# A change to a kernel

A Trainium2 kernel in raw Bass. Each change is traced through the code before it is run; then its result is given, and at the end why.

## The inputs

From the reference program:

~~~python
D_MODEL = 1024
BATCH = 1
SEQ = 512
DEPTH = 2
SSM_WIDTH = D_MODEL // 4
MLSTM_WIDTH = D_MODEL // 4
NSA_WIDTH = D_MODEL // 2
D_MIX = SSM_WIDTH + MLSTM_WIDTH + NSA_WIDTH
SSM_GROUP = 16
SSM_GROUPS = SSM_WIDTH // SSM_GROUP
SSM_STATE = 64
DT_MIN = 1e-3
DT_MAX = 1e-1
MLSTM_HEADS = 4
MLSTM_HEAD_DIM = MLSTM_WIDTH // MLSTM_HEADS
MLSTM_CHUNK = 128
MLSTM_CONV = 4
NSA_HEAD_DIM = 64
NSA_HEADS = NSA_WIDTH // NSA_HEAD_DIM
NSA_KV_GROUPS = 2
NSA_KV_WIDTH = NSA_KV_GROUPS * NSA_HEAD_DIM
CMP_BLOCK = 32
CMP_STRIDE = 16
CMP_HIDDEN = 256
SEL_BLOCK = 64
SEL_TOPN = 8
WINDOW = 256
Q_BLOCK = 128
FORCE_SCORE = 1e4
NEG_INF = -1e30
ROPE_THETA = 500000.0
ROPE_DIMS = NSA_HEAD_DIM // 4
D_FF = 4 * D_MODEL
EPS = 1e-6
D_IN = SSM_WIDTH + 4 * MLSTM_WIDTH + 2 * MLSTM_HEADS + NSA_WIDTH + 6 * NSA_KV_WIDTH + 3 * NSA_HEADS
kernel_name = 'hybrid_s5_mlstm_nsa_sandwich'
F32 = jnp.float32
~~~

The reference program's inputs, by name, type and shape:

~~~text
x: float32 [1, 512, 1024]
positions: int32 [1, 512]
ln_mix_pre: float32 [2, 1024]
ln_mix_post: float32 [2, 1024]
ln_mlp_pre: float32 [2, 1024]
ln_mlp_post: float32 [2, 1024]
w_in: float32 [2, 1024, 2592]
w_out: float32 [2, 1024, 1024]
ssm_lambda_re: float32 [2, 16, 64]
ssm_lambda_im: float32 [2, 16, 64]
ssm_b_re: float32 [2, 16, 64, 16]
ssm_b_im: float32 [2, 16, 64, 16]
ssm_c_re: float32 [2, 16, 16, 64]
ssm_c_im: float32 [2, 16, 16, 64]
ssm_d: float32 [2, 256]
ssm_log_dt: float32 [2, 16]
ssm_w_glu: float32 [2, 256, 256]
mlstm_conv: float32 [2, 4, 512]
mlstm_b_i: float32 [2, 4]
mlstm_b_f: float32 [2, 4]
cmp_pe_k: float32 [2, 32, 64]
cmp_w1_k: float32 [2, 2048, 256]
cmp_w2_k: float32 [2, 256, 64]
cmp_pe_v: float32 [2, 32, 64]
cmp_w1_v: float32 [2, 2048, 256]
cmp_w2_v: float32 [2, 256, 64]
gn_ssm: float32 [2, 256]
gn_mlstm: float32 [2, 256]
gn_nsa: float32 [2, 512]
mlp_w1: float32 [2, 1024, 4096]
mlp_w2: float32 [2, 4096, 1024]
~~~

## The kernel

This version passes the check below. Parts that the changes do not touch are left out, as marked.

~~~python
from contextlib import ExitStack
import concourse.bass as bass
from concourse import mybir
F32 = mybir.dt.float32
F32R = mybir.dt.float32r
I32 = mybir.dt.int32
ALU = mybir.AluOpType
ACT = mybir.ActivationFunctionType
AX = mybir.AxisListType.X
P = 128
DEPTH, D, T = 2, 1024, 512
NT = T // P
KD = D // P
SSM, MLS, NSA = D // 4, D // 4, D // 2
NG, GH, NP_ = 16, 16, 64
NJ = NG * NP_ // P
L = P
MH, HD, KCONV = 4, 64, 4
NH, NGR = NSA // HD, 2
R = NH // NGR
CB, CS_, CHID = 32, 16, 256
NCMP = T // CS_ - CB // CS_ + 1
WIN = 256
FF = 4 * D
EPS = 1e-6
NEG = -2.0 ** 99
THETA, ROT = 500000.0, HD // 8
D_IN = SSM + 4 * MLS + 2 * MH + NSA + 6 * NGR * HD + 3 * NH
ZF = SSM + 2 * MLS
ZT = D_IN - ZF
ZV, ZO, ZI, ZFG, ZQ = 0, MLS, 2 * MLS, 2 * MLS + MH, 2 * MLS + 2 * MH
ZKC = ZQ + NSA
GW = NGR * HD
ZVC, ZKS, ZVS, ZKW, ZVW = (ZKC + n * GW for n in range(1, 6))
ZG = ZKC + 6 * GW
R_PRE, R_MLP, R_GN, R_D, R_CONV = 0, 8, 16, 24, 26
R_PEK, R_PEV = R_CONV + 4 * KCONV, R_CONV + 4 * KCONV + CB // 2
R_LR = R_PEV + CB // 2
R_LI = R_LR + NJ
R_DT = 96
NROW = R_DT + NJ
TWO_PI = 6.283185307179586
# ... lines 43 to 45 left out
ROUND = 1.5 * 2.0 ** 23
ROUND13 = 1.5 * 2.0 ** 10
PI_IN = 3.1415925
NRAW, NSPLIT = 6, 4
(S_DT, S_X, S_MAG, S_TH, S_R, S_ABS, S_SIN, S_COS, S_ARE, S_AIM, S_DEN, S_RDEN, S_E, S_GRE, S_GIM, S_RHI, S_RLO,
 S_IRE, S_IIM, S_T0, S_T1, S_T2, S_T3) = range(23)
N_PARAMS = 9
COMPRESSED, SELECTED, WINDOW = range(3)
def key_tiles(i):
    return ([(SELECTED, n) for n in range(i + 1)] + [(WINDOW, n) for n in range(max(0, i - WIN // P), i + 1)]
            + [(COMPRESSED, 0)])
def reduce_angle(dve, link, out, angle, whole):
    link(dve.tensor_scalar(whole, angle, 1.0 / TWO_PI, ROUND, ALU.mult, ALU.add))
    link(dve.tensor_scalar(whole, whole, ROUND, None, ALU.subtract))
    for c in (C1, C2, C3):
        link(dve.scalar_tensor_tensor(out, whole, -c, angle, ALU.mult, ALU.add))
        angle = out
    link(dve.tensor_scalar(out, out, PI_IN, -PI_IN, ALU.min, ALU.max))
def absolute(dve, out, x):
    return dve.scalar_tensor_tensor(out, x, -1.0, x, ALU.mult, ALU.max)
def low(dve, g, fl, fh, sq_t, s):
    dve.wait_ge(s["f_hi"], g + 1)
    dve.tensor_tensor(fl[:, g % 16], sq_t[:, g % 2], fh[:, g % 16].bitcast(F32), ALU.subtract).then_inc(s["f_lo"], 1)
def weight_units(t, layer):
    units = []
    cols = [(0, 512), (512, ZF)] + [(ZF + a, min(ZF + a + 512, D_IN)) for a in range(0, ZT, 512)]
    for a, b in cols:
        for k in range(KD):
            units.append((t["w_in"][layer, k * P:(k + 1) * P, a:b], "split", b - a))
    for name in ("cmp_w1_k", "cmp_w1_v"):
# ... lines 76 to 78 left out
    for half in range(2):
        for k in range(KD):
            units.append((t["w_out"][layer, k * P:(k + 1) * P, half * 512:half * 512 + 512], "split", 512))
    for part in range(2):
        for c in range(4):
            for k in range(KD):
                a = part * FF // 2 + c * 512
                units.append((t["mlp_w1"][layer, k * P:(k + 1) * P, a:a + 512], "split", 512))
# ... lines 87 to 91 left out
def build(nc, t, out):
    ctx = ExitStack()
    with ctx:
        at = [nc.sbuf_base]
        place = {}
        def over(name, shape, under, dt=F32):
            return nc.alloc_sbuf_tensor_at(name, shape, dt, offset=place[under])
        def sb(name, shape, dt=F32):
            place[name] = at[0]
            size = 4
            for n in shape[1:]:
                size *= n
            size = (size + 31) // 32 * 32
            tensor = nc.alloc_sbuf_tensor_at(name, shape, dt, offset=at[0])
            at[0] += size
            return tensor
        at[0] = (at[0] + 31) // 32 * 32
        h = sb("h", [P, NT, D])
        xh = sb("xh", [P, KD, T], F32R)
        xl = sb("xl", [P, KD, T], F32R)
        raw = sb("raw", [P, NRAW, 512])
        wh = sb("wh", [P, NSPLIT, 512], F32R)
# ... lines 114 to 144 left out
        w2c = sb("w2c", [P, 2, 2, HD])
        bnat = sb("bnat", [P, 2, NJ, GH])
        cnat = sb("cnat", [P, 2, 2, NP_])
        stat = sb("stat", [P, 4, NT])
        small = sb("small", [P, 24, NJ])
        shared = at[0]
        z = sb("z", [P, NT, ZT])
# ... lines 152 to 154 left out
        work = at[0]
        vr = sb("vr", [P, NJ, T])
        vi = over("vi", [P, NJ, T], "fbuf")
        ctab = sb("ctab", [P, NJ, L + 1])
        stab = sb("stab", [P, NJ, L + 1])
        bd = sb("bd", [P, 2, NJ, 32])
        bT = sb("bT", [P, 4, P], F32R)
        bTl = over("bTl", [P, 4, P], "bd", F32R)
# ... lines 163 to 169 left out
        at[0] = work
        tang = sb("tang", [P, NJ, L + 1])
        tnum = sb("tnum", [P, NJ, L + 1])
        assert at[0] <= work + NJ * T * 4
        tred = over("tred", [P, NJ, L + 1], "fbuf")
        at[0] = work
        qk = sb("qk", [P, 4, T])
# ... lines 177 to 225 left out
        ps = [ctx.enter_context(nc.psum_tensor(f"ps{n}", [P, 512], F32)) for n in range(8)]
        def sems(text):
            made = {name: ctx.enter_context(nc.semaphore(name)) for name in text.split()}
            numbers = [x.num for x in made.values()]
            assert numbers == list(range(numbers[0], numbers[0] + len(numbers)))
            return made, range(numbers[0], numbers[0] + len(numbers))
        once, _ = sems("x_landed rows_landed rows_ready rows_turned x_squared pool_made rope_ready rope_trig setup_steps stored")
        s, layer_sems = sems("""
# ... lines 234 to 245 left out
        def chain(engine, semaphore):
            count = [0]
            def link(instruction):
                count[0] += 1
                instruction.then_inc(semaphore, 1)
                engine.wait_ge(semaphore, count[0])
            return link
# ... lines 253 to 256 left out
        with nc.Block() as block:
            @block.sync
            def _(sp):
# ... lines 260 to 276 left out
                for one in range(DEPTH):
                    conv = t["mlstm_conv"][one].rearrange("k (c p) -> (k c) p", p=P)
                    sp.dma_start(prow[R_CONV:R_CONV + conv.shape[0], one, :], conv).then_inc(once["rows_landed"], 16)
                sp.dma_start(dt8[R_DT:R_DT + NJ, :, :], t["ssm_log_dt"].rearrange("l (j g) -> j l g", g=2),
                             allow_slow_non_contiguous=True).then_inc(once["rows_landed"], 16)
                sp.wait_ge(once["x_landed"], 32)
# ... lines 283 to 285 left out
                def keep_where(tile, pattern, base, mult, fill, op=ALU.is_ge):
                    link(pool.affine_select(out=tile, in_=tile, pattern=pattern, base=base,
                                            channel_multiplier=mult, compare_op=op, fill=fill))
# ... lines 289 to 315 left out
            N_POOL = 14 + 2 + ROT + 17 + 1
            @block.vector
            def _(dve):
# ... lines 319 to 322 left out
                    link(dve.tensor_reduce(par[:, parity:parity + 1], bones[:, GH * parity:P:2 * GH], AX, ALU.add))
                link(dve.tensor_scalar(par[:, 0:2], par[:, 0:2], float(GH), None, ALU.mult))
                link(dve.tensor_scalar(par[:, 2:4], par[:, 0:2], -1.0, None, ALU.mult))
                link(dve.tensor_copy(identr[:], ident[:]))
                link(dve.tensor_scalar(onesr[:], ident[:], 0.0, 1.0, ALU.mult, ALU.add))
                link(dve.tensor_copy(wmaskT[:], wmaskT_f[:]))
                link(dve.tensor_copy(cmaskT[:], cmaskT_f[:]))
                dve.wait_ge(once["x_landed"], 32)
                link(dve.tensor_copy(posf[:], posi[:]))
                link(dve.tensor_tensor(sinr[:], posf[:].unsqueeze(2).to_broadcast([P, NT, ROT]),
                                       small[:, 0:1, :].to_broadcast([P, NT, ROT]), ALU.mult))
                reduce_angle(dve, link, sinr[:], sinr[:], cosr[:])
                absolute(dve, cosr[:], sinr[:]).then_inc(once["rope_ready"], 1)
                dve.wait_ge(once["rows_landed"], 16 * (11 + DEPTH))
                dve.tensor_copy(prow[R_DT:R_DT + NJ, :, :].rearrange("j l (g p) -> j l g p", g=2),
                                dt8[R_DT:R_DT + NJ, :, :].unsqueeze(3).to_broadcast([NJ, DEPTH, 2, NP_])).then_inc(
                    once["rows_ready"], 1)
                dve.wait_ge(once["rows_turned"], 1)
                link(dve.tensor_copy(pcols[:], ps[7][:, 0:DEPTH * NROW].rearrange("p (l n) -> p l n", l=DEPTH)))
            @block.tensor
            def _(pe):
                pe.wait_ge(once["rows_ready"], 1)
                for one in range(DEPTH):
                    last = pe.transpose(ps[7][:, one * NROW:(one + 1) * NROW], prow[:, one], ident[0:NROW, 0:NROW])
                last.then_inc(once["rows_turned"], 1)
            @block.scalar
            def _(act):
                act.wait_ge(once["rope_ready"], 1)
                act.activation(cosr[:], cosr[:], ACT.Sin, bias=consts[:, 0:1], scale=-1.0).then_inc(once["rope_trig"], 1)
                act.activation(sinr[:], sinr[:], ACT.Sin).then_inc(once["rope_trig"], 1)
                act.wait_ge(once["rope_trig"], 2)
                act.wait_ge(once["x_landed"], 32)
                for i in range(NT):
                    act.activation(junk[:], h[:, i], ACT.Square, accum_out=stat[:, 0, i:i + 1]).then_inc(once["x_squared"], 1)
                    act.wait_ge(once["x_squared"], i + 1)
        with nc.Fori(0, DEPTH) as layer:
            with nc.Block() as block:
                units, widths = weight_units(t, layer)
                splits = [n for n, unit in enumerate(units) if unit[1] == "split"]
                wholes = [n for n, unit in enumerate(units) if unit[1] == "whole"]
                order = {n: k for kind in (splits, wholes) for k, n in enumerate(kind)}
                N_SPLIT = len(splits)
                def unit_tile(n, ring=None):
                    return raw[:, n % NRAW, 0:units[n][2]]
                def landed(engine, n):
                    engine.wait_ge(raw_landed[n % NRAW], 16 * (n // NRAW + 1))
                blocks = []
                first = 0
                for n, width in enumerate(widths):
                    blocks.append((first, KD, n < 2, width))
                    first += KD
                for part in (("out",), ("up", "down"), ("up", "down")):
                    for what in part:
                        for _ in range(4 if what == "up" else 2):
                            deep = FF // 2 // P if what == "down" else KD
                            blocks.append((first, deep, what == "up", 512))
                            first += deep
                assert first == N_SPLIT
                B_IN, B_OUT = 0, 6
                in_banks = [4, 2, 4, 4, 4, 4]
                B_UP, B_DOWN = (8, 14), (12, 18)
                N_IN = 6 * KD
                tile_of = [NT - 1 - v // NGR for v in range(NT * NGR)]
                att = [(v, kind, n) for v in range(NT * NGR) for kind, n in key_tiles(tile_of[v])]
                att_end = [sum(x[0] <= v for x in att) for v in range(NT * NGR)]
                LAG = 3
                begin = [0] + att_end[:-1]
                pace = (begin[-1] - 3) / (R * (NT * NGR - 1) - 1)
                maxima_after, diagonals_after = {}, {}
                for head in range(R * (NT * NGR - 1)):
                    n = int(head * pace)
                    v, r = 1 + head // R, head % R
                    maxima_after.setdefault(n, []).append((v, r))
                    if r == R - 1:
                        assert n <= begin[v] - 2
                        diagonals_after.setdefault(max(n, begin[v - 1]), []).append(v)
                N_VA = 4 + 1 + 2 * NT + 2
                @block.sync
                def _(sp):
                    def load(tile, src, slow=False, landed="params_landed"):
                        params.append(sp.dma_start(tile, src, allow_slow_non_contiguous=slow).then_inc(s[landed], 16))
                    def load_unit(n):
                        src, kind, width = units[n]
                        tile = unit_tile(n)
                        if kind == "whole":
                            tile = tile.rearrange("p (j c) -> p j c", j=2)
                        sp.dma_start(tile, src).then_inc(raw_landed[n % NRAW], 16)
                    params = []
                    for n in range(NRAW):
                        load_unit(n)
                    load(bnat[:, 0], t["ssm_b_re"][layer].rearrange("(j g) p h -> (g p) j h", g=2))
                    load(bnat[:, 1], t["ssm_b_im"][layer].rearrange("(j g) p h -> (g p) j h", g=2))
                    load(cnat[:, 0], t["ssm_c_re"][layer].rearrange("(c g) h p -> (g h) c p", c=2))
                    load(cnat[:, 1], t["ssm_c_im"][layer].rearrange("(c g) h p -> (g h) c p", c=2))
                    load(gateb[:, 0:1], t["mlstm_b_i"][layer].unsqueeze(1), True)
                    load(gateb[:, 1:2], t["mlstm_b_f"][layer].unsqueeze(1), True)
                    load(wglu[:], t["ssm_w_glu"][layer].rearrange("(c p) n -> p c n", p=P))
                    load(w2c[:, 0], t["cmp_w2_k"][layer].rearrange("(c p) n -> p c n", p=P))
                    load(w2c[:, 1], t["cmp_w2_v"][layer].rearrange("(c p) n -> p c n", p=P))
                    assert len(params) == N_PARAMS
                    for n in range(NRAW, len(units)):
                        before = n - NRAW
                        sp.wait_ge(s["w_lo" if units[before][1] == "split" else "whole_used"], order[before] + 1)
                        if n == N_IN:
                            sp.wait_ge(s["s5_bu"], NJ)
                            for a, gains in enumerate(("ln_mix_post", "ln_mlp_post")):
                                sp.dma_start(gpost[:, a], t[gains][layer].partition_broadcast(P)).then_inc(s["gains_landed"], 16)
                        load_unit(n)
                @block.gpsimd
                def _(pool):
                    def split_low(k):
                        pool.wait_ge(s["w_hi"], k + 1)
                        n = splits[k]
                        width = units[n][2]
                        pool.tensor_tensor(wl[:, k % NSPLIT, 0:width], unit_tile(n), wh[:, k % NSPLIT, 0:width].bitcast(F32),
                                           ALU.subtract).then_inc(s["w_lo"], 1)
                    pool.memset(qkr[:, :, 0:KCONV - 1], 0.0).then_inc(s["m_pad"], 1)
                    for k in range(N_IN):
                        split_low(k)
                    pool.wait_ge(s["s5_ypre"], 2)
                    conv_link = chain(pool, s["conv_steps"])
                    for n in range(2, 4):
                        for k in range(KCONV):
                            tap = pcol[:, R_CONV + 4 * k + n:R_CONV + 4 * k + n + 1].to_broadcast([P, T])
                            into = ctmp[:] if k else qk[:, n]
                            conv_link(pool.tensor_tensor(into, qkr[:, n, k:k + T], tap, ALU.mult))
                            if k:
                                last = pool.tensor_tensor(qk[:, n], qk[:, n], ctmp[:], ALU.add)
                                if k < KCONV - 1:
                                    conv_link(last)
                        last.then_inc(s["m_conv_k"], 1)
# ... lines 454 to 475 left out
                    def diagonals(v):
                        slot = v % 2
                        pool.wait_ge(s["n_max"], R * (v + 1))
                        if v >= 2:
                            pool.wait_ge(s["n_shifted"], att_end[v - 2])
                        for kind in (COMPRESSED, WINDOW):
                            shift = am[:, v % 4].rearrange("p (r k) -> p k r", k=3)[:, kind].unsqueeze(2)
                            pool.tensor_tensor(diag[:, slot, kind], nident[:].unsqueeze(1).to_broadcast([P, R, P]),
                                               shift.to_broadcast([P, R, P]), ALU.mult).then_inc(s["n_diag_rest"], 1)
                    def summed(v):
                        i, g = tile_of[v], v % NGR
                        to = ytok[:, i, MLS + g * R * HD:MLS + (g + 1) * R * HD].rearrange("p (r d) -> p r d", r=R)
                        pool.wait_ge(s["n_o"], v + 1)
                        pool.tensor_tensor(to, prod[:, v % 2, :, 0], prod[:, v % 2, :, 1], ALU.add).then_inc(s["n_y"], 1)
                        pool.wait_ge(s["n_y"], 2 * v + 1)
                        pool.tensor_tensor(to, to, prod[:, v % 2, :, 2], ALU.add).then_inc(s["n_y"], 1)
                    for k in range(N_IN, N_IN + NSPLIT - 1):
                        split_low(k)
                    diagonals(0)
                    for n in range(len(att) + LAG):
                        if n - LAG + 1 in att_end:
                            summed(att_end.index(n - LAG + 1))
                        for v in diagonals_after.get(n, ()):
                            diagonals(v)
# ... lines 500 to 509 left out
                def _(act):
                    link = chain(act, s["act_steps"])
                    def split_high(k):
                        n = splits[k]
                        width = units[n][2]
                        landed(act, n)
                        if k >= NSPLIT:
                            act.wait_ge(s["w_used"], k - NSPLIT + 1)
                        act.activation(wh[:, k % NSPLIT, 0:width], unit_tile(n), ACT.Copy).then_inc(s["w_hi"], 1)
# ... lines 519 to 532 left out
                    def product_done(engine, b):
                        engine.wait_ge(s["w_used"], blocks[b][0] + blocks[b][1])
                    squared = [0]
                    def square(src, into, squares=junk):
                        if squared[0]:
                            act.wait_ge(s["ssq"], squared[0])
                        act.activation(squares[:, 0:src.shape[-1]], src, ACT.Square, accum_out=into).then_inc(s["ssq"], 1)
                        squared[0] += 1
                    def root(n):
                        act.wait_ge(s["msq"], n + 1)
                        act.activation(stat[:, 2, :], stat[:, 1, :], ACT.Sqrt).then_inc(s["rms"], 1)
                    def stream_squares(before):
                        for i in range(NT):
                            act.wait_ge(s["h_new"], before + i + 1)
                            square(h[:, i], stat[:, 0, i:i + 1])
                    def turned_high(first, gains, count0):
                        for k in range(KD):
                            act.wait_ge(s["turned"], first + k + 1)
                            act.activation(xh[:, k], ps[k][:], ACT.Identity, scale=pcol[:, gains + k:gains + k + 1]).then_inc(
                                s["x_hi"], 1)
# ... lines 553 to 567 left out
                    def take_half(b):
                        product_done(act, b)
                        for i in range(NT):
                            last = act.activation(fbuf[:, i, 512 * (b % 2):512 * (b % 2) + 512], ps[4 * (b % 2) + i][:], ACT.Copy)
                        last.then_inc(s["evacuated"], 1)
                    def s5_dt():
                        act.activation(small[:, S_DT], pcol[:, R_DT:R_DT + NJ], ACT.Exp).then_inc(s["s5_dt"], 1)
                    def s5_trig():
                        act.wait_ge(s["s5_ang"], 1)
                        act.activation(small[:, S_MAG], small[:, S_X], ACT.Exp)
                        act.activation(small[:, S_SIN], small[:, S_R], ACT.Sin)
                        act.activation(small[:, S_COS], small[:, S_ABS], ACT.Sin, bias=consts[:, 0:1], scale=-1.0).then_inc(
                            s["s5_trig"], 1)
                    def s5_tables():
                        act.wait_ge(s["s5_phase"], 2)
                        act.activation(stab[:], tred[:], ACT.Sin).then_inc(s["s5_table"], 1)
                        act.activation(ctab[:], tang[:], ACT.Sin, bias=consts[:, 0:1], scale=-1.0).then_inc(s["s5_table"], 1)
                    root(0)
                    for k in range(NSPLIT - 1):
                        split_high(k)
                    act.wait_ge(s["cols_ready"], 1)
                    turned_high(0, R_PRE, 0)
                    s5_dt()
                    splits_for(range(B_IN, B_OUT), take_in, {6: s5_trig, 12: s5_tables}, done=NSPLIT - 1)
                    for n in range(2):
                        act.wait_ge(s["s5_ypre"], n + 1)
                        act.activation(tmp[:, 2 + n], tmp[:, n], ACT.Gelu_apprx_tanh).then_inc(s["s5_gelu"], 1)
                    for n in range(2):
                        act.wait_ge(s["s5_glu"], n + 1)
                        act.activation(tmp[:, n], ps[6 + n][:], ACT.Sigmoid).then_inc(s["s5_sig"], 1)
                    for n in range(2):
                        act.wait_ge(s["s5_ms"], n + 1)
                        act.activation(tmp[:, n], ps[4 + n][:], ACT.Sqrt, bias=consts[:, 1:2]).then_inc(s["s5_rt"], 1)
                    act.wait_ge(s["m_fx"], 1)
                    link(act.activation(rows[:, 6], rows[:, 6], ACT.Exp, scale=-1.0))
                    act.activation(rows[:, 6], rows[:, 6], ACT.Ln, bias=1.0).then_inc(s["m_ln"], 1)
                    act.wait_ge(s["m_rows"], 1)
                    act.activation(rows[:, 5:8], rows[:, 5:8], ACT.Exp).then_inc(s["m_exp"], 1)
                    for n in range(4):
                        act.wait_ge(s["whole_used"], len(wholes))
                        act.activation(hg[:, n], ps[6][:, n * NGR * NCMP:(n + 1) * NGR * NCMP], ACT.Gelu_apprx_tanh).then_inc(s["n_hid"], 1)
                    for n in range(4):
                        act.wait_ge(s["m_conv" if n < 2 else "m_conv_k"], n % 2 + 1)
                        act.activation(qk[:, n], qk[:, n], ACT.Silu).then_inc(s["m_qk"], 1)
                    act.wait_ge(s["s5_done"], 2)
                    act.activation(so[:], z[:, :, ZO:ZO + MLS], ACT.Sigmoid).then_inc(s["m_so"], 1)
                    act.activation(gate[:], z[:, :, ZG:ZG + 3 * NH], ACT.Sigmoid).then_inc(s["n_gate"], 1)
                    for head in range(MH):
                        act.wait_ge(s["m_arg"], head + 1)
                        act.activation(wT[:, head], wT[:, head], ACT.Exp).then_inc(s["m_w"], 1)
                    act.wait_ge(s["n_rope"], 2)
                    for i in range(NT):
                        act.activation(qa[:, i].rearrange("p r g d -> p g r d"),
                                       z[:, i, ZQ:ZQ + NSA].rearrange("p (g r d) -> p g r d", g=NGR, r=R),
                                       ACT.Copy).then_inc(s["n_qa"], 1)
                    for r in range(R):
                        act.wait_ge(s["n_qT"], r + 1)
                        act.activation(qh[:, r], ps[r][:], ACT.Copy).then_inc(s["n_q"], 1)
                    for n in range(2):
                        act.wait_ge(s["n_kT"], n + 3)
                        act.wait_ge(s["n_va"], 1)
                        for g in range(NGR):
                            rows_ = slice(g * HD, (g + 1) * HD)
                            last = act.activation(ksh[rows_, n, g], ps[5 + n][rows_, :], ACT.Copy)
                        last.then_inc(s["n_kh"], 1)
                    act.wait_ge(s["n_kcT"], 1)
                    act.wait_ge(s["n_va"], N_VA - 1)
                    for g in range(NGR):
                        rows_ = slice(g * HD, (g + 1) * HD)
                        last = act.activation(kch[rows_, g, 0:NCMP], ps[7][rows_, 0:NCMP], ACT.Copy)
                    last.then_inc(s["n_kch"], 1)
                    def head_squares(v):
                        act.wait_ge(s["n_y"], 2 * (v + 1))
                        act.activation(gsq[:, tile_of[v]], ytok[:, tile_of[v]], ACT.Square).then_inc(s["g_sq"], 1)
                    for k in range(N_IN, N_IN + NSPLIT - 1):
                        split_high(k)
                    for n in range(len(att)):
                        act.wait_ge(s["n_shifted"], n + 1)
                        if n >= 4:
                            act.wait_ge(s["n_av"], n - 3)
                        act.activation(pT[:, n % 4], ps[2 + n % 4][:].rearrange("p (r q) -> p r q", r=R), ACT.Exp,
                                       scale=HD ** -0.5).then_inc(s["n_exp"], 1)
                        if n - LAG - 2 in att_end[1:-1:NGR]:
                            head_squares(att_end.index(n - LAG - 2))
                    head_squares(NT * NGR - 1)
                    act.wait_ge(s["g_ms"], 1)
                    act.activation(gst[:, 1], gst[:, 0], ACT.Sqrt).then_inc(s["g_rt"], 1)
                    for k in range(2):
                        act.activation(xh[:, k], su[:, k], ACT.Copy).then_inc(s["x_hi"], 1)
                    for k in range(2, KD):
                        act.wait_ge(s["turned"], KD + k - 1)
                        act.activation(xh[:, k], ps[k][:], ACT.Identity, scale=pcol[:, R_GN + k:R_GN + k + 1]).then_inc(
                            s["x_hi"], 1)
                    def take_out(b):
                        product_done(act, b)
                        half = b - B_OUT
                        for i in range(NT):
                            square(ps[4 * (b % 2) + i][:], stat[:, 3 * half, i:i + 1], junkz)
                        if half == 1:
                            root(1)
                            stream_squares(0)
                            root(2)
                            turned_high(2 * KD - 2, R_MLP, 0)
                    def take_down(b):
                        half = b - B_DOWN[1]
                        for i in range(NT):
                            act.wait_ge(s["f_sum"], NT * half + i + 1)
                            square(fbuf[:, i, 512 * half:512 * half + 512], stat[:, 3 * half, i:i + 1])
                        if half == 1:
                            root(3)
                    def take_up(part):
                        def take(b):
                            product_done(act, b)
                            for n in range(4):
                                f = 4 * (b - B_UP[part]) + n
                                g = 16 * part + f
                                if g >= 2:
                                    act.wait_ge(s["f_sq"], g - 1)
                                act.activation(act_t[:, g % 2], ps[4 * (b % 2) + n][:], ACT.Relu).then_inc(s["f_relu"], 1)
                                if g >= 1 and f >= 1:
                                    high(g - 1)
                            if b == B_UP[part] + 3:
                                high(16 * part + 15)
                        return take
                    def high(g):
                        act.wait_ge(s["f_sq"], g + 1)
                        if g == 16:
                            product_done(act, B_DOWN[0] + 1)
                        act.activation(fh[:, g % 16], sq_t[:, g % 2], ACT.Copy).then_inc(s["f_hi"], 1)
                    def take(b):
                        if b < B_UP[0]:
                            take_out(b)
                        elif b < B_DOWN[0]:
                            take_up(0)(b)
                        elif b < B_UP[1]:
                            take_half(b)
                        elif b < B_DOWN[1]:
                            take_up(1)(b)
                        else:
                            take_down(b)
                    splits_for(range(B_OUT, len(blocks)), take, done=NSPLIT - 1)
                    stream_squares(NT)
                    act.wait_ge(s["ssq"], squared[0])
                @block.vector
                def _(dve):
                    link = chain(dve, s["dve_steps"])
                    def tt(out_, a, b, op):
                        return dve.tensor_tensor(out_, a, b, op)
                    SQUARES = (0, 2 * NT, 3 * NT, 5 * NT)
                    def root_mean(n):
                        if n:
                            dve.wait_ge(s["ssq"], SQUARES[n])
                        if n % 2:
                            link(tt(stat[:, 0, :], stat[:, 0, :], stat[:, 3, :], ALU.add))
                        dve.tensor_scalar(stat[:, 1, :], stat[:, 0, :], 1.0 / D, EPS, ALU.mult, ALU.add).then_inc(s["msq"], 1)
                        dve.wait_ge(s["rms"], n + 1)
                        link(dve.reciprocal(stat[:, 1, :], stat[:, 2, :]))
                    def pre_norm(n):
                        root_mean(n)
                        for i in range(NT):
                            dve.tensor_scalar(fbuf[:, i], h[:, i], stat[:, 1, i:i + 1], None, ALU.mult).then_inc(s["normed"], 1)
                    def turned_low(first, gains):
                        for k in range(KD):
                            dve.wait_ge(s["x_hi"], first + k + 1)
                            dve.scalar_tensor_tensor(xl[:, k], ps[k][:], pcol[:, gains + k:gains + k + 1], xh[:, k].bitcast(F32),
                                                     ALU.mult, ALU.subtract).then_inc(s["x_lo"], 1)
                    def post_norm(n, which):
                        root_mean(n)
                        for i in range(NT):
                            if which:
                                dve.wait_ge(s["f_gain"], NT + i + 1)
                            dve.scalar_tensor_tensor(h[:, i], fbuf[:, i], stat[:, 1, i:i + 1], h[:, i], ALU.mult,
                                                     ALU.add).then_inc(s["h_new"], 1)
                    def sm_(n):
                        return small[:, n]
# ... lines 743 to 745 left out
                    turned_low(0, R_PRE)
                    lr, li = pcol[:, R_LR:R_LR + NJ], pcol[:, R_LI:R_LI + NJ]
                    dve.wait_ge(s["s5_dt"], 1)
                    link(tt(sm_(S_X), lr, sm_(S_DT), ALU.mult))
# ... lines 750 to 754 left out
                    link(tt(sm_(S_RLO), sm_(S_R), sm_(S_RHI), ALU.subtract))
                    table = [P, NJ, L + 1]
                    stepb = steps[:].unsqueeze(1).to_broadcast(table)
                    link(tt(tang[:], sm_(S_RHI).unsqueeze(2).to_broadcast(table), stepb, ALU.mult))
# ... lines 759 to 778 left out
                    link(dve.memset(bd[:], 0.0))
                    wide = [P, NJ, GH]
                    gre, gim = (sm_(n).unsqueeze(2).to_broadcast(wide) for n in (S_GRE, S_GIM))
                    t0 = tmp[:, 0, 0:NJ * GH].rearrange("p (j c) -> p j c", j=NJ)
                    t1 = tmp[:, 1, 0:NJ * GH].rearrange("p (j c) -> p j c", j=NJ)
                    for part, (a, b), op in ((0, (0, 1), ALU.add), (1, (1, 0), ALU.subtract)):
                        link(tt(t0, gre, bnat[:, a], ALU.mult))
# ... lines 786 to 808 left out
                    def by_chunk(ap):
                        return ap.rearrange("p (c l) -> p c l", c=NT)
                    def cos_sin(j):
                        return (ctab[:, j, 0:L].unsqueeze(1).to_broadcast(chunked),
                                stab[:, j, 0:L].unsqueeze(1).to_broadcast(chunked))
                    for j in range(NJ):
                        cos_, sin_ = cos_sin(j)
                        dve.wait_ge(s["s5_bu"], j + 1)
# ... lines 817 to 825 left out
                    for c in range(NT):
                        for j in range(NJ):
                            decay = sm_(S_MAG)[:, j:j + 1].to_broadcast([P, L])
                            for v, start in ((vr, S_IRE), (vi, S_IIM)):
# ... lines 830 to 833 left out
                        if c < NT - 1:
# ... lines 835 to 840 left out
                            link(tt(sm_(S_IIM), sm_(S_T2), sm_(S_T3), ALU.add))
                    for j in range(NJ):
                        cos_, sin_ = cos_sin(j)
                        re_, im_ = by_chunk(vr[:, j]), by_chunk(vi[:, j])
# ... lines 845 to 850 left out
                        dve.wait_ge(s["s5_x"], j + 1)
                    dve.wait_ge(s["s5_x"], NJ)
                    def rope(x, heads):
                        shape = [P, NT, heads, ROT]
                        size = NT * heads * ROT
                        ts = [rtmp[:, n, 0:size].rearrange("p (i a c) -> p i a c", i=NT, a=heads) for n in range(4)]
                        cos_, sin_ = (v[:].unsqueeze(2).to_broadcast(shape) for v in (cosr, sinr))
                        x1, x2 = x[:, :, :, 0:ROT], x[:, :, :, ROT:2 * ROT]
                        tt(ts[0], x1, cos_, ALU.mult)
                        tt(ts[1], x2, sin_, ALU.mult)
                        tt(ts[2], x2, cos_, ALU.mult)
                        link(tt(ts[3], x1, sin_, ALU.mult))
                        tt(x1, ts[0], ts[1], ALU.subtract)
                        return tt(x2, ts[2], ts[3], ALU.add)
# ... lines 865 to 1006 left out
                    def diagonals(v):
                        slot = v % 2
                        if v >= 2:
                            dve.wait_ge(s["n_shifted"], att_end[v - 2])
                        dve.wait_ge(s["n_max"], R * (v + 1))
                        shift = am[:, v % 4].rearrange("p (r k) -> p k r", k=3)[:, SELECTED].unsqueeze(2)
                        tt(diag[:, slot, SELECTED], nident[:].unsqueeze(1).to_broadcast([P, R, P]),
                           shift.to_broadcast([P, R, P]), ALU.mult).then_inc(s["n_diag"], 1)
                    def gated(v):
                        i, g, slot = tile_of[v], v % NGR, v % 2
                        dve.wait_ge(s["n_av"], att_end[v])
                        if v >= 2:
                            dve.wait_ge(s["n_y"], 2 * (v - 1))
# ... lines 1020 to 1035 left out
                    diagonals(0)
                    for n in range(len(att) + LAG):
                        if n - LAG + 1 in att_end:
                            gated(att_end.index(n - LAG + 1))
                        for v, r in maxima_after.get(n, ()):
                            maxima(v, r)
# ... lines 1042 to 1054 left out
                    for k in range(2):
                        dve.wait_ge(s["x_hi"], KD + k + 1)
                        tt(xl[:, k], su[:, k], xh[:, k].bitcast(F32), ALU.subtract).then_inc(s["x_lo"], 1)
                    for k in range(2, KD):
                        dve.wait_ge(s["x_hi"], KD + k + 1)
                        dve.scalar_tensor_tensor(xl[:, k], ps[k][:], pcol[:, R_GN + k:R_GN + k + 1], xh[:, k].bitcast(F32),
                                                 ALU.mult, ALU.subtract).then_inc(s["x_lo"], 1)
# ... lines 1062 to 1071 left out
                    pre_norm(2)
                    turned_low(2 * KD, R_MLP)
                    for part in range(2):
                        for g in range(16 * part, 16 * part + 16):
# ... lines 1076 to 1092 left out
                def _(pe):
                    def product(b, inputs=None, between=()):
                        first, deep, on_features, width = blocks[b]
                        group = 4 * (b % 2) if b >= B_OUT else 0
                        between = dict(between)
                        def bank_free(k, n):
                            if 0 < b < B_OUT and k == 0:
                                pe.wait_ge(s["bank_out"], sum(in_banks[:b - 1]) + min(n, in_banks[b - 1] - 1) + 1)
                        def bank_done(k, n, last):
                            if b < B_OUT and k == deep - 1 and n < in_banks[b] - 1:
                                last.then_inc(s["bank_done"], 1)
                        hi, lo = (fh, fl) if b in (B_DOWN[0], B_DOWN[0] + 1, B_DOWN[1], B_DOWN[1] + 1) else (xh, xl)
                        for k in range(deep):
                            unit = first + k
                            slot = unit % NSPLIT
                            pe.wait_ge(s["w_lo"], unit + 1)
                            if inputs:
                                pe.wait_ge(s[inputs[0]], inputs[1] + max(k + 1, inputs[2]))
                            if on_features:
                                for n in range(width // P):
                                    cols = slice(n * P, (n + 1) * P)
                                    bank_free(k, n)
                                    for m, (w, x) in enumerate(((wh, hi), (wh, lo), (wl, hi))):
                                        last = pe.matmul(ps[group + n][:], w[:, slot, cols], x[:, k], start=k == 0 and m == 0,
                                                         stop=k == deep - 1 and m == 2)
                                    bank_done(k, n, last)
                            else:
                                for i in range(NT):
                                    rows_ = slice(i * P, (i + 1) * P)
                                    bank_free(k, i)
                                    for m, (x, w) in enumerate(((hi, wh), (hi, wl), (lo, wh))):
                                        last = pe.matmul(ps[group + i][:, 0:width], x[:, k, rows_], w[:, slot, 0:width],
                                                         start=k == 0 and m == 0, stop=k == deep - 1 and m == 2)
                                    bank_done(k, i, last)
                            last.then_inc(s["w_used"], 1)
                            if k in between:
                                between[k]()
                    def turn(src, bank, count, ready, before, order=range(NT)):
                        for n, i in enumerate(order):
                            pe.wait_ge(s[ready], before + n + 1)
                            for k in range(count):
                                last = pe.transpose(ps[bank + k][:, i * P:(i + 1) * P], src[:, i, k * P:(k + 1) * P], ident[:])
                                if n == NT - 1:
                                    last.then_inc(s["turned"], 1)
                    turn(fbuf, 0, KD, "normed", 0)
                    def s5_turn():
                        pe.wait_ge(s["x_lo"], KD)
                        pe.wait_ge(s["s5_nat"], 1)
                        for n in range(4):
                            last = pe.transpose(ps[4][:, n * P:(n + 1) * P],
                                                bd[:, n // 2, 4 * (n % 2):4 * (n % 2) + 4].rearrange("p j c -> p (j c)"),
                                                ident[:])
                        last.then_inc(s["s5_natT"], 1)
                        for n in range(4):
                            last = pe.transpose(ps[5][:, n * P:(n + 1) * P], cb[:, n // 2, n % 2], ident[:])
                        last.then_inc(s["s5_natT"], 1)
                    def s5_input(j):
                        def run():
                            if j == 0:
                                pe.wait_ge(s["s5_mats"], 1)
                            if j >= 2:
                                pe.wait_ge(s["s5_rot"], j - 1)
                            rows_ = slice(32 * (j % 4), 32 * (j % 4) + 32)
                            for part in range(2):
                                mat = slice(2 * part + j // 4, 2 * part + j // 4 + 1)
                                for m, (w, x) in enumerate(((bT, suh), (bT, sul), (bTl, suh))):
                                    last = pe.matmul(ps[4 + 2 * (j % 2) + part][:], w[rows_, mat.start], x[rows_, j // 4],
                                                     start=m == 0, stop=m == 2)
                            last.then_inc(s["s5_bu"], 1)
                        return run
                    s5_steps = {2 * KD - 1: s5_turn}
                    s5_steps.update({2 * KD + 1 + j: s5_input(j) for j in range(NJ)})
                    for b in range(B_OUT):
                        product(b, ("x_lo", 0, 4) if b == 0 else None,
                                {k - b * KD: step for k, step in s5_steps.items() if k // KD == b})
                    for n in range(2):
                        for q in range(4):
                            rows_ = slice(32 * q, 32 * q + 32)
                            pe.wait_ge(s["s5_x"], 4 * n + q + 1)
                            for part, v in enumerate((vr, vi)):
                                last = pe.matmul(ps[4 + n][rows_, :], cT[:, part, n, rows_], v[:, 4 * n + q], start=part == 0,
                                                 stop=part == 1)
                        last.then_inc(s["s5_y"], 1)
                    pe.wait_ge(s["bank_out"], sum(in_banks))
                    for n, a in enumerate((ZI, ZFG)):
                        for i in range(NT):
                            last = pe.transpose(ps[n][0:MH, i * P:(i + 1) * P], z[:, i, a:a + MH], ident[:])
                    last.then_inc(s["m_gateT"], 1)
                    def keys_turned(bank, a):
                        for i in range(NT):
                            last = pe.transpose(ps[bank][:, i * P:(i + 1) * P], z[:, i, a:a + GW], ident[:])
                        last.then_inc(s["n_kT"], 1)
                    pe.wait_ge(s["n_rope"], 1)
                    keys_turned(2, ZKC)
                    keys_turned(3, ZVC)
                    pe.wait_ge(s["s5_gelu"], 2)
                    for m in range(2):
                        for c in range(2):
                            last = pe.matmul(ps[6 + m][:], wglu[:, c, m * P:(m + 1) * P], tmp[:, 2 + c], start=c == 0, stop=c == 1)
                        last.then_inc(s["s5_glu"], 1)
                    for m in range(2):
                        pe.wait_ge(s["s5_sq"], m + 1)
                        pe.matmul(ps[4 + m][:], bones[:], tmp[:, m], start=True, stop=True).then_inc(s["s5_ms"], 1)
                    pe.wait_ge(s["s5_sig"], 2)
                    pe.wait_ge(s["n_flat"], 2)
                    for k, n in enumerate(wholes):
                        kv, j0 = k // (len(wholes) // 2), 2 * (k % (len(wholes) // 2))
                        pe.wait_ge(raw_landed[n % NRAW], 16 * (n // NRAW + 1))
                        for jj in range(2):
                            for c in range(2):
                                col = (2 * kv + c) * NGR * NCMP
                                last = pe.matmul(ps[6][:, col:col + NGR * NCMP],
                                                 raw[:, n % NRAW, jj * CHID + c * P:jj * CHID + (c + 1) * P],
                                                 flat[:, kv, j0 + jj].rearrange("p g n -> p (g n)"),
                                                 start=k == 0 and jj == 0 and c == 0, stop=j0 + jj == CB // 2 - 1,
                                                 skip_group_check=True)
                        last.then_inc(s["whole_used"], 1)
                    pe.wait_ge(s["m_exp"], 1)
                    for a, row in enumerate((0, 5, 6, 7)):
                        for c in range(NT):
                            col = (a * NT + c) * MH
                            pe.transpose(ps[2][:, col:col + MH], rows[:, row, c * L:(c + 1) * L], ident[0:MH, 0:MH])
                    for a in range(2):
                        last = pe.matmul(ps[3][:, a * NT:(a + 1) * NT], sel2[:, a], rows[:, 5, L - 1:T:L], start=True, stop=True)
                    last.then_inc(s["m_colT"], 1)
                    pe.wait_ge(s["s5_rt"], 2)
                    pe.wait_ge(s["n_hid"], 4)
                    for head in range(MH):
                        pe.matmul(ps[4 + head][:], sel[:, head], rows[:, 4], start=True, stop=True).then_inc(s["m_bc"], 1)
                    pe.wait_ge(s["m_qk"], 4)
                    for n in range(2):
                        for c in range(NT):
                            last = pe.transpose(ps[n][:, c * L:(c + 1) * L], qk[:, 2 + n, c * L:(c + 1) * L], ident[:])
                        last.then_inc(s["m_kT"], 1)
                    for head in range(MH):
                        pe.wait_ge(s["m_arg"], head + 1)
                        rows_ = slice(HD * (head % 2), HD * (head % 2) + HD)
# ... lines 1230 to 1278 left out
                    def scores(v, r):
                        i, g = tile_of[v], v % NGR
                        n_win = min(i + 1, WIN // P + 1)
                        bank = 0 if v else 2 * r
                        if v:
                            pe.wait_ge(s["n_max"], R * v + r)
                        q = qh[:, r, i * P:(i + 1) * P]
                        pe.matmul(ps[bank][:, 0:(i + 1) * P], q, ksh[:, 0, g, 0:(i + 1) * P], start=True, stop=True)
                        pe.matmul(ps[bank + 1][:, 0:n_win * P], q, ksh[:, 1, g, (i + 1 - n_win) * P:(i + 1) * P], start=True,
                                  stop=True)
                        pe.matmul(ps[bank + 1][:, 384:384 + 32], q, kch[:, g, 0:32], start=True, stop=True).then_inc(
                            s["n_score"], 1)
                    def shifted(n):
                        v, kind, tile = att[n]
                        i, g, slot = tile_of[v], v % NGR, v % 2
                        cols = slice(tile * P, (tile + 1) * P)
# ... lines 1295 to 1320 left out
                    def values(n):
                        v, kind, tile = att[n]
                        g = v % NGR
                        pe.wait_ge(s["n_exp"], n + 1)
                        first = n == 0 or att[n - 1][0] != v
                        if first and v:
                            pe.wait_ge(s["n_o"], v)
                        final = n + 1 == att_end[v]
                        val = vca[:, g] if kind == COMPRESSED else vsw[:, kind - SELECTED, tile, g]
                        for r in range(R):
# ... lines 1331 to 1336 left out
                    for r in range(R):
                        scores(0, r)
                    for n in range(len(att) + LAG):
                        if n < len(att):
                            shifted(n)
                        under_way = n < len(att) and n >= LAG and att[n - LAG][0] == att[n][0]
                        if under_way:
                            for v, r in maxima_after.get(n, ()):
                                scores(v, r)
                        if n >= LAG:
                            values(n - LAG)
                        if not under_way:
                            for v, r in maxima_after.get(n, ()):
                                scores(v, r)
                    turn(ytok, 2, KD - 2, "g_y", 0, tile_of[::NGR])
                    for b in range(B_OUT, B_OUT + 2):
                        product(b, ("x_lo", KD, 4) if b == B_OUT else None)
                    turn(fbuf, 0, KD, "normed", NT)
                    for part in range(2):
                        for n in range(4):
# ... lines 1357 to 1359 left out
                            elif n >= 2:
                                pe.wait_ge(s["f_sq"], 16 * part + 4 * (n - 1))
                            product(b, ("x_lo", 2 * KD, 4) if b == B_UP[0] else None)
                        pe.wait_ge(s["f_sq"], 16 * part + 12)
                        product(B_DOWN[part], ("f_lo", 16 * part, 0))
# ... lines 1365 to 1368 left out
            def _(sp):
                sp.dma_start(out[0].rearrange("(i p) d -> p i d", p=P), h[:]).then_inc(once["stored"], 16)
                sp.wait_ge(once["stored"], 16)
def kernel(**inputs):
# ... lines 1373 to 1377 left out
    for name, value in inputs.items():
        a = np.ascontiguousarray(value)
        arrays[f"in_{name}"] = a
        tensors[name] = nc.dram_tensor(f"in_{name}", a.shape, mybir.dt.from_np(a.dtype), kind="ExternalInput").ap()
    out = nc.dram_tensor("out", (1, T, D), F32, kind="ExternalOutput").ap()
# ... lines 1383 to 1386 left out
~~~

## The check

Each version is built for the chip and then run in the instruction-level simulator with its race detector on. The run must end, and the outputs must be finite and agree with the reference within bounds. A version can fail by a data race, a semaphore race, a deadlock, NaN or inf, wrong values, a read of memory that it has not written, or a refusal by the build. The simulator fills memory that was never written with NaN and refuses most reads of bytes that still belong to an earlier tile.

## Change 1, to the kernel above

~~~diff
--- before.py
+++ after.py
@@ -647,9 +647,11 @@
                             act.wait_ge(s["n_av"], n - 3)
                         act.activation(pT[:, n % 4], ps[2 + n % 4][:].rearrange("p (r q) -> p r q", r=R), ACT.Exp,
                                        scale=HD ** -0.5).then_inc(s["n_exp"], 1)
-                        if n - LAG - 2 in att_end[1:-1:NGR]:
+                        if n - LAG - 2 in att_end[1::NGR]:
                             head_squares(att_end.index(n - LAG - 2))
-                    head_squares(NT * NGR - 1)
+                    for v in range(1, NT * NGR, NGR):
+                        if att_end[v] + LAG + 2 >= len(att):
+                            head_squares(v)
                     act.wait_ge(s["g_ms"], 1)
                     act.activation(gst[:, 1], gst[:, 0], ACT.Sqrt).then_inc(s["g_rt"], 1)
                     for k in range(2):
@@ -1160,8 +1162,8 @@
                                                      start=m == 0, stop=m == 2)
                             last.then_inc(s["s5_bu"], 1)
                         return run
-                    s5_steps = {2 * KD - 1: s5_turn}
-                    s5_steps.update({2 * KD + 1 + j: s5_input(j) for j in range(NJ)})
+                    s5_steps = {2 * KD - 2: s5_turn}
+                    s5_steps.update({2 * KD - 1 + j + j // 4: s5_input(j) for j in range(NJ)})
                     for b in range(B_OUT):
                         product(b, ("x_lo", 0, 4) if b == 0 else None,
                                 {k - b * KD: step for k, step in s5_steps.items() if k // KD == b})
~~~

### Trace

1. The diff, in order.
 - Hunk 1, ACT: the list that triggers `head_squares` becomes `att_end[1::NGR]`, and the trailing `head_squares(NT * NGR - 1)` becomes a filtered loop. Touched: `gsq`, `ytok`, `n_y`, `g_sq`.
 - Hunk 2, PE: `s5_turn` moves from unit 15 to 14, and `s5_input(j)` from 17+j to 15+j+j//4. Touched: `ps[4]` to `ps[7]`, `s5_natT`, `s5_bu`, `s5_mats`, `s5_rot`.

2. Hunk 1, numbers. `tile_of` = 3,3,2,2,1,1,0,0. `key_tiles` gives 8, 7, 5 and 3 entries for tiles 3, 2, 1 and 0. So `att_end` = 8,16,23,30,35,40,43,46 and `len(att)` = 46. The old slice is 16,30,40, firing at n = 21, 35, 45 for v = 1, 3, 5. The new slice adds 46, which would need n = 51, and n ends at 45.

3. Is any v run twice or dropped at the end? `att_end[v] + 5 >= 46` is tested with 21, 35, 45 and 51, so only v = 7 runs. The instruction stream is identical: four squares, 1, 3, 5 in the loop and 7 after it. The boundary value 45 belongs to the loop alone.

4. Hunk 2, keys. `s5_turn` is at 14; the inputs are at 15,16,17,18 for j = 0..3 and 20,21,22,23 for j = 4..7. No keys collide. With KD = 8, block 1 runs local k = 6 (turn) and 7 (j = 0); block 2 runs 0,1,2 and 4..7. All nine steps are still issued, j ascending, so `s5_bu` still reaches 8.

5. Do the PSUM banks clash with the product under way? Blocks below B_OUT have group 0: block 1 writes `ps[0]` and `ps[1]`, block 2 `ps[0]` to `ps[3]`. The turn uses 4 and 5; input j uses 4,5 (even) or 6,7 (odd). Earlier owners of 4..7 are the transposed features, read by ACT and by `turned_low`; `x_lo` >= KD closes that. Each transpose or matmul group is issued whole between two units of the product, in banks 4 to 7, which the product under way does not use, so its accumulation in `ps[0]` to `ps[3]` is not broken.

6. Can s5_input(0) overwrite `ps[4]`, `ps[5]` before the transposed matrices are taken? It still waits `s5_mats` >= 1, whose producer lies in omitted lines. For j = 2 the wait is `s5_rot` >= 1, for j = 7 `s5_rot` >= 6, so each pair of banks keeps its reader guard.

7. Are `suh` and `sul` written before unit 15? They hold SSM columns 0..255, banks 0 and 1 of block 0. Before the move, block 2 had waited `bank_out` 5 and 6 ahead of input 0. Now PE has only waited 1 and 2 in block 1. Those values cover exactly banks 0 and 1 of block 0. The writer of `suh`/`sul` and its place relative to `s5_mats` are in the omitted lines (`take_in` and the vector block). The printed guard for the operands is `s5_mats`, and it remains.

8. Does stalling earlier form a cycle? At the turn, PE has finished unit 14, so `w_used` = 15. `split_high(k)` needs k-3, so ACT can reach k = 18, past the hooks numbered 6 and 12 under either plausible indexing. `s5_trig` waits on DVE's angle and `s5_tables` on `s5_phase`; DVE's printed code up to `bd` follows `x_hi` and `s5_dt`, available earlier. A cycle would need DVE or ACT to require block 1's finished product before `s5_nat`; no printed line does so.

9. At input 0, `w_used` = 16 and block 1's `bank_done` has been incremented before `between[k]()` runs, so `take_in(1)` has its product. At j = 2 (unit 17) `w_used` = 18, allowing ACT up to k = 21. DVE's rotation needs `s5_bu` j+1 and possibly the tables; input 0 and input 1 precede the first `s5_rot` wait. At j = 7, `s5_rot` 6 needs only `s5_bu` 6. No cycle appears.

10. Do later users of the order break? SP waits `s5_bu` >= NJ before `gpost`, and that count now arrives earlier, at unit 23. PE's final products read `vr`, `vi` after `s5_x`, unchanged. DVE writes `vr` over `tang` and `vi` over `tred` sooner, but only behind its own waits on the tables; part of that loop is left out.

11. Weighing. Hunk 1 is an identity. In hunk 2 the riskiest new access is input 0's read of `suh`/`sul` ahead of block 2's `bank_out` waits; `s5_mats` is its guard, with `bank_out` 2 already met. A remaining risk is an unseen dependence on block 1's completion. The forecast is a pass.

Verdict before the run: it passes the check (chance of passing: 82 in 100).

### Result

The version passed the check.

## Why change 1 passed

A near version read memory that it had not written, or went out of bounds:

~~~text
RuntimeError: Attempt to read data for sbuf tensor gsq_142 (id: 99) accessed memory that's potentially conflicting with
  - z_90 (line 105, 
~~~

From that version to this one:

~~~diff
--- before.py
+++ after.py
@@ -386,5 +386,5 @@
                 att = [(v, kind, n) for v in range(NT * NGR) for kind, n in key_tiles(tile_of[v])]
                 att_end = [sum(x[0] <= v for x in att) for v in range(NT * NGR)]
-                LAG = 4
+                LAG = 3
                 begin = [0] + att_end[:-1]
                 pace = (begin[-1] - 3) / (R * (NT * NGR - 1) - 1)
@@ -648,7 +648,9 @@
                         act.activation(pT[:, n % 4], ps[2 + n % 4][:].rearrange("p (r q) -> p r q", r=R), ACT.Exp,
                                        scale=HD ** -0.5).then_inc(s["n_exp"], 1)
-                        if n - LAG - 2 in att_end[1:-1:NGR]:
+                        if n - LAG - 2 in att_end[1::NGR]:
                             head_squares(att_end.index(n - LAG - 2))
-                    head_squares(NT * NGR - 1)
+                    for v in range(1, NT * NGR, NGR):
+                        if att_end[v] + LAG + 2 >= len(att):
+                            head_squares(v)
                     act.wait_ge(s["g_ms"], 1)
                     act.activation(gst[:, 1], gst[:, 0], ACT.Sqrt).then_inc(s["g_rt"], 1)
@@ -1161,6 +1163,6 @@
                             last.then_inc(s["s5_bu"], 1)
                         return run
-                    s5_steps = {2 * KD - 1: s5_turn}
-                    s5_steps.update({2 * KD + 1 + j: s5_input(j) for j in range(NJ)})
+                    s5_steps = {2 * KD - 2: s5_turn}
+                    s5_steps.update({2 * KD - 1 + j + j // 4: s5_input(j) for j in range(NJ)})
                     for b in range(B_OUT):
                         product(b, ("x_lo", 0, 4) if b == 0 else None,
~~~

The squares are easiest to lose at the end of the attention loop. `att_end` is 8, 16, 23, 30, 35, 40, 43, 46, and `n` stops at 45. `head_squares` for v = 1, 3, 5 is issued at `att_end[v] + LAG + 2`. With `LAG = 3` that is 21, 35 and 45, so v = 5 lands on the last trip and v = 7 comes after the loop.

The near version has `LAG = 4` and the slice `att_end[1:-1:NGR]`, which gives 22, 36 and 46. Trip 46 does not exist, so v = 5, the squares of tile 1, is never issued, while the tail issues only v = 7. That fits the message: a read of `gsq` met bytes still belonging to `z`. The reading instruction is not printed; likely a count of `g_sq` was met by tile 0's square in place of tile 1's.

Here `LAG` is 3, and the tail takes every odd v with `att_end[v] + LAG + 2 >= len(att)`. The test is the exact complement of the in-loop trigger, so each square is issued once for either `LAG`. At 3 it emits the old stream. The deciding rule comes from the code and the message.

On PE, the earlier S5 turn keeps its wait on `s5_nat` and the earlier inputs keep theirs on `s5_mats` and `s5_rot`, and they use banks 4 to 7 while blocks 1 and 2 use 0 to 3. Their producers are left out; the run passed.

The trace in hindsight. The forecast was right. Steps 2 and 3 decided the first place: triggers 21, 35, 45 and 51 against a last trip of 45, with only v = 7 left to the tail. They had in hand the boundary on which the near version failed. Steps 4, 5 and 7 recount correctly: units 14, 15 to 18 and 20 to 23, banks 4 to 7, and `bank_out` 5 and 6 before against 1 and 2 now. Steps 7 to 10 leaned on left-out lines for the writer of `suh` and `sul`, the hook indexing in `splits_for`, and the guards over `tang` and `tred`. The pass settles for the simulator that none of these raced or stalled; a chip was not run.

To carry over. When per-item work is triggered inside a loop at an index plus a lag, compare the largest trigger with the last trip, and check that the tail issues exactly the items whose trigger falls outside. Recount this whenever the lag or the slice changes.
